# A change to a kernel

A Trainium2 kernel in raw Bass. Each change is traced through the code before it is run; then its result is given, and at the end why.

## The inputs

From the reference program:

~~~python
D_MODEL = 1024
BATCH = 1
SEQ = 256
DEPTH = 1
CHUNK = 64
EPS = 1e-6
GLA_HEADS = 4
GLA_DK = 128
GLA_DV = 128
GLA_LOWRANK = 16
GLA_TAU = 16.0
GLA_QK = GLA_HEADS * GLA_DK
GLA_V = GLA_HEADS * GLA_DV
SGU_GROUPS = 4
SGU_GROUP_DIM = 128
SGU_BLOCK = 128
SGU_W = SGU_GROUPS * SGU_GROUP_DIM
PEER_HEADS = 8
PEER_DKEY = 256
PEER_NKEYS = 128
PEER_TOPK = 16
PEER_EXPERTS = PEER_NKEYS * PEER_NKEYS
PEER_TOKEN_BLOCK = 128
IN_COLS = (GLA_QK, GLA_QK, GLA_V, GLA_V, GLA_LOWRANK, SGU_W, SGU_W, D_MODEL, D_MODEL)
IN_WIDTH = sum(IN_COLS)
ATTN_HEADS = 8
ATTN_QK_DIM = 32
ATTN_V_DIM = 2 * ATTN_QK_DIM
ATTN_WIDTH = ATTN_HEADS * ATTN_V_DIM
Q_BLOCK = 128
SSM_HEADS = 16
SSM_HEAD_DIM = 64
SSM_WIDTH = SSM_HEADS * SSM_HEAD_DIM
SSM_GROUPS = 2
SSM_HEADS_PER_GROUP = SSM_HEADS // SSM_GROUPS
SSM_STATE = 128
CONV_WIDTH = 4
CHUNK_2 = 128
MIX_WIDTH = ATTN_WIDTH + SSM_WIDTH
D_FF = 2816
Q_COLS = ATTN_HEADS * 2 * ATTN_QK_DIM
K_COLS = ATTN_HEADS * 2 * ATTN_QK_DIM
def setup_inputs(seed=0):
    out = dict(first_inputs(seed))
    for name, value in second_inputs(seed + 1).items():
        if name != "x":
            out[name + "_2"] = value
    return out
def setup_inputs(seed=0):
    import zlib
    import numpy as np
    out = dict(_drawn_inputs(seed))
    spreads = {}
    factors = {'gla_norm_g': 7.925,
     'sgu_ln_g': 11.824,
     'sgu_ln_b': 11.82,
     'sgu_b': 8.311,
     'lambda_q1_2': 8.0,
     'lambda_k1_2': 6.248,
     'lambda_k2_2': 45.925,
     'attn_subln_g_2': 3.068,
     'conv_b_2': 3.429,
     'ffn2_post_g_2': 3.571,
     'norm2_g': 2.829}
    for name, (base, spread) in spreads.items():
        noise = np.random.default_rng([zlib.crc32(name.encode()), seed]).standard_normal(out[name].shape)
        drawn = base * np.exp(spread * noise) if base else spread * noise
        out[name] = __import__('jax').numpy.asarray(drawn.astype(out[name].dtype))
    for name, factor in factors.items():
        out[name] = (out[name] * factor).astype(out[name].dtype)
    return out
~~~

## The kernel

This version passes the check below. Parts that the changes do not touch are left out, as marked.

~~~python
import math
from contextlib import ExitStack
import concourse.bass as bass
from concourse import mybir
P = 128
T, D = 256, 1024
NT, NK = T // P, D // P
RING = 3
PART = 1024
ITEM = 2 * PART
NBUF = 3
EPS = 1e-6
# ... lines 13 to 20 left out
NF = FF // P
AT_H, AT_D, AT_V = 8, 32, 64
LAMBDA_INIT = 0.8 - 0.6 * math.exp(0.0)
SSM_H, SSM_G, SSM_P = 16, 2, 64
# ... lines 25 to 63 left out
def _part(main=None, other=None):
    global _parts, _counted
    if main is None and other is None:
        _counted += 1
        PART_END[_parts] = ("part_used", _counted)
    else:
        PART_END[_parts] = other or ("main", main)
    _parts += 1
# ... lines 72 to 75 left out
def _by_feature(a, b, wa, wb):
    _part(), _part(main=a), _use((a, wa)), _part(), _part(main=b), _use((b, wb))
def _by_token(a, b, who):
    _part(), _part(), _part(), _part(main=b), _use((a, who), (b, who))
_use(("alr", "dve"))
_by_feature("q0", "q1", "dve", "dve")
_use(("z0", "dve"), ("z1", "dve"))
_by_token("k0", "k1", "dve")
_by_token("v0", "v1", "dve")
_use(("d0", "act"), ("d1", "act"), ("tot", "act"))
_by_token("r0", "r1", "act")
_by_token("su0", "su1", "act")
_use(*[(f"kv{n}", "dve") for n in range(4)])
_by_token("sv0", "sv1", "act")
_use(*[(n, "dve") for n in ("oe0", "oo0", "oe1", "oo1")])
_by_token("ga00", "ga01", "act")
_by_token("ga10", "ga11", "act")
_use(("mx0", "dve"), ("mx1", "dve"))
_by_token("gb00", "gb01", "act")
_by_token("gb10", "gb11", "act")
assert _parts == S_WA
def _wide(name, count, order=range(4)):
    for _ in range(count - 1):
        _part()
    _part(main=f"{name}3")
    _use(*[(f"{name}{i}", "dve") for i in order])
BY_HALF = (0, 2, 1, 3)
_wide("pa", 4)
_wide("pb", 4, BY_HALF)
_by_token("ho0", "ho1", "dve")
_by_token("ho2", "ho3", "dve")
assert _parts == S_WQ
for _h in range(8):
    _part(), _part(main=f"wq{_h}"), _use((f"wq{_h}", "act"))
    if _h:
        _use((f"sc{_h - 1}", "act"))
_use(("sc7", "act"))
assert _parts == S_EXP
for _n in range(EARLY):
    _part(other=("h_done", _n + 1))
for _n in range(EARLY):
    _part(other=("a_used", _n + 1))
assert _parts == S_LATE and BESIDE % FOUR == 0 and EARLY % UN == 0 and (P - 2 - EARLY) % UN == 0
_part(other=("h_done", EARLY + 1)), _part(other=("h_done", EARLY + 2))
for _n in range(EARLY, P - 2):
    _part(other=("h_done", _n + 3)), _part(other=("a_used", _n + 1))
_part(other=("a_used", P - 1)), _part(main="ex3")
_use(*[(f"ex{i}", "dve") for i in BY_HALF])
# ... lines 124 to 134 stand in the diff
FFA_COUNT = _counted
_feed_forward(0, "fa")
_use(("dt", "dve"))
for _j in range(3):
    _by_feature(f"xb{2 * _j}", f"xb{2 * _j + 1}", "dve", "dve")
_by_feature("aq0", "aq1", "dve", "dve")
_use(("cum", "act"), *[(f"ss{i}", "act") for i in range(4)], ("cb", "dve"))
_by_feature("ak0", "ak1", "dve", "dve")
_use(*[(f"ss{i}", "act") for i in range(4, 8)])
for _r in range(4):
    _use(*[(f"at{i}", "dve") for i in range(4 * _r, 4 * _r + 4)])
    _part(main="av1" if _r == 3 else None)
_use(("av0", "act"), ("av1", "act"))
_by_token("zz0", "zz1", "act")
_use(("yd0", "dve"), ("yd1", "dve"), ("st0", "act"), ("st1", "act"))
_by_token("zz2", "zz3", "act")
_use(("yo0", "dve"), ("yo1", "dve"), ("ao0", "dve"), ("ao1", "dve"), ("yd2", "dve"), ("yd3", "dve"))
assert _parts == S_WM
_wide("wm", 12)
assert _parts == S_FFB
FFB_COUNT = _counted
_feed_forward(NF, "fb")
assert _parts == S_END
MAIN_AT = {name: i for i, (name, _) in enumerate(MAIN)}
OWN_BANK = {"av0": 4, "av1": 5, "wm0": 4, "wm1": 5}
MAIN_BANK, _n = [], 0
for _name, _ in MAIN:
    MAIN_BANK.append(OWN_BANK.get(_name, _n % 4))
    _n += _name not in OWN_BANK
I_G, I_PRE = EXP0 + FIRST // 2, EXP0 + EARLY // 2
def ring_of(n, turn, two, three):
    if n < two:
        return n % turn
    if n < three:
        return (two + (n - two) % 2) % turn
    return (two + (n - three)) % turn
PART_BUF = [ring_of(p, NBUF, S_G, S_PRE) for p in range(S_END)]
ITEM_SLOT = [ring_of(i, RING, I_G, I_PRE) for i in range(ITEMS)]
SPARE_BUF, SPARE_SLOT = (S_G + 2) % NBUF, (I_G + 2) % RING
def before_in(ring, n):
    return next((m for m in range(n - 1, -1, -1) if ring[m] == ring[n]), None)
T_PART = {"n1": -3, "ya": S_WA - 9, "yb": S_WA, "mg": S_WO - 1, "n2": S_WQ - 1, "idx": S_G - 2,
          "ffa": S_FFA - 2, "mix": S_MIX - 2, "dtt": S_MIX + 1, "xs": S_AK - 1, "bm": S_AK - 1, "pt": S_WM - 1, "att": S_WM - 1,
          "ssm": S_WM + 2, "ffb": S_FFB - 2}
# ... lines 179 to 199 left out
def program(nc, x, panels1, experts, ffa, panels2, ffb, cols, conv_cols, w_low, w_gate_up, w_sgu, k12, w_dt,
# ... lines 201 to 209 left out
    with ctx:
# ... lines 211 to 215 left out
        whi = sb("whi", [P, NBUF, PART], f32r)
        wlo = sb("wlo", [P, NBUF, PART], f32r)
# ... lines 218 to 277 left out
        WB1 = cut(NBUF * PART // 2).bitcast(bf16).rearrange("p (b n) -> p b n", b=NBUF)
# ... lines 279 to 308 left out
        YOFF = cut(D)
# ... lines 310 to 313 left out
        WD = cut(NK, SSM_H)
# ... lines 315 to 319 left out
        AMAX, ASUM = cut(16, 2), cut(16, 2)
# ... lines 321 to 334 left out
        HID, HAf = sel[:, 0:2], sel[:, 2]
        RSB, RSB2 = YOFF[:, 0:T], prf[:, 0:T]
# ... lines 337 to 347 left out
        dve_step, act_step, dve_hidden = sem("dve_step"), sem("act_step"), sem("dve_hidden")
# ... lines 349 to 368 left out
        gu_done, silu_done, fa_ready, fa_used = sem("gu_done"), sem("silu_done"), sem("fa_ready"), sem("fa_used")
# ... lines 370 to 414 left out
        def half(item, h):
            return raw[:, ITEM_SLOT[item], PART * h:PART * h + PART]
# ... lines 417 to 421 left out
        def wait_part_used(eng, p):
# ... lines 423 to 425 left out
            else:
                eng.wait_ge({"part_used": part_used, "h_done": h_done, "a_used": a_used, "gu_done": gu_done,
                             "fa_used": fa_used}[kind], n)
# ... lines 429 to 544 left out
        def _(pe):
            def transposes(stage, srcs, norm=None, waits=None, pieces=None, scales=None):
                for j in range((len(srcs) + 3) // 4):
# ... lines 548 to 551 left out
                    for n, (q, s) in enumerate(four[0::2] + four[1::2]):
# ... lines 553 to 556 left out
                        if scales is None:
                            last = pe.transpose(t_bank(stage, j)[:, P * q:P * q + P], s, ident[:, :])
                        else:
                            last = pe.matmul(t_bank(stage, j)[:, P * q:P * q + P], s, scales[:, q % 2, :], start=True,
                                             stop=True)
                    last.then_inc(t_done, 1)
            def tile_transposes(stage, src, arrive, scales=None):
# ... lines 564 to 566 left out
                for tt in range(NT):
                    for j in range(pairs):
                        arrive(tt, j // 2)
                        for q in range(2):
                            c = slice(P * (2 * q + tt), P * (2 * q + tt) + P)
                            k = 2 * j + q
                            if scales is None:
                                last = pe.transpose(t_bank(stage, j)[:, c], src[:, tt, P * k:P * k + P], ident[:, :])
                            else:
                                last = pe.matmul(t_bank(stage, j)[:, c], src[:, tt, P * k:P * k + P], scales[:, tt, :],
# ... lines 577 to 630 left out
            def last_two(outs, parts, acts, used, arrive=None):
# ... lines 632 to 636 left out
                v_part(outs, parts[0], acts[0], False, False, (3,))[-1].then_inc(used, 1)
# ... lines 638 to 779 left out
            tile_transposes("n2", X, lambda tt, hf: pe.wait_ge(norm_out, tt + 1), scales=DG)
# ... lines 781 to 874 left out
                for s in range(UN):
                    output(i * UN + s, S_PRE + s, i * UN + (S_PRE + s + 1), s % 2)
            for b in range(2):
                pe.wait_ge(part_lo, S_LATE + b + 1)
                hidden_wide(S_LATE + b, b)
            with pe.Fori(0, (P - 2 - EARLY) // UN, 1) as i:
                for s in range(UN):
                    expert(i * UN + (EARLY + s), S_LATE + 2 + 2 * s, s % 2)
            output(P - 2, S_EXP + 2 * P - 2, S_EXP + 2 * P - 1, 0)
            output(P - 1, S_EXP + 2 * P - 1, S_EXP + 2 * P, 1, stop=True)
            def feed_forward(s0, base, outs):
                fb = base
                def scales():
                    pe.wait_ge(rs_ready, 4 if base else 2)
                    spread_scales(1, bank(outs[3]))
                def gate_up(f, p, lo, b, wait_bank=True, spread=False):
                    if spread and base:
                        scales()
                    pe.wait_ge(part_lo, lo)
                    if wait_bank:
                        pe.wait_ge(fa_ready, f + (fb - 1))
                    u_wide(ps[:, 6 - 2 * b], p).then_inc(part_used, 1)
                    if spread and not base:
                        scales()
                    pe.wait_ge(part_lo, lo + 1)
                    u_wide(ps[:, 7 - 2 * b], p + 1).then_inc(gu_done, 1)
                def down(f, p, lo, b, start=False, stop=False):
                    pe.wait_ge(part_lo, lo)
                    pe.wait_ge(fa_ready, f + (fb + 1))
                    last = v_part([bank(name) for name in outs], p, hidden_acts(b), start, stop)
                    if stop:
                        for ins in last:
                            ins.then_inc(main_done, 1)
                    else:
                        last[-1].then_inc(fa_used, 1)
                for name in outs:
                    claim(pe, name)
                gate_up(0, s0, s0 + 1, 0, wait_bank=base > 0)
                def chunk(f, s, start=False):
                    gate_up(f + 1, s0 + 2 + 3 * s, f * 3 + (s0 + 3), (s + 1) % 2, wait_bank=not start,
                            spread=start)
                    down(f, s0 + 4 + 3 * s, f * 3 + (s0 + 5), s % 2, start=start)
                for f in range(2):
                    chunk(f, f, start=(f == 0))
# ... lines 919 to 929 stand in the diff
                        pe.wait_ge(fa_first, 2 if base else 1)
                    else:
                        pe.wait_ge(fa_ready, NF + fb)
                pe.wait_ge(part_lo, s0 + 3 * NF - 1)
                pe.wait_ge(fa_ready, NF - 1 + fb)
                last_two([bank(name) for name in outs], (s0 + 3 * NF - 2, s0 + 3 * NF - 1), (hidden_acts(0), hidden_acts(1)),
                         fa_used, last_hidden)
            transposes("ffa", tiles(X, NK), pieces=lambda n: read_out(pe, f"ex{BY_HALF[n]}"))
            new_stream("ffa")
            feed_forward(S_FFA, 0, [f"fa{i}" for i in range(4)])
            tile_transposes("mix", X, lambda tt, hf: pe.wait_ge(x_piece, 2 * tt + hf + 1))
            new_stream("mix")
            pe.wait_ge(small_split, 2)
            claim(pe, "dt")
            for k in range(NK):
                chunk_in(k)
                c = slice(SSM_H * k, SSM_H * k + P)
                last = products(bank("dt")[:, 0:T], (HAh[:, 0, c], HAl[:, 0, c]),
                                (XTh[:, k], XTl[:, k], XTh[:, k]), False, k == 0, k == NK - 1)
            last.then_inc(main_done, 1)
            claim(pe, "xb0")
            claim(pe, "xb2")
            for c in range(2):
                pe.wait_ge(part_lo, S_XB + c + 1)
                u_part(bank("xb0")[:, T * c:T * c + T], S_XB + c).then_inc(main_done if c else part_used, 1)
                if c == 0:
                    pe.wait_ge(rs_ready, 3)
                    spread_scales(1, bank("xb2"))
            read_out(pe, "dt")
            t_claim(pe, "dtt", 0)
            for tt in range(NT):
                last = pe.transpose(t_bank("dtt", 0)[:, SSM_H * tt:SSM_H * tt + SSM_H],
                                    DTT[0:SSM_H, P * tt:P * tt + P], ident[0:SSM_H, 0:SSM_H])
            last.then_inc(t_done, 1)
            for j in range(1, 6):
                by_feature([f"xb{j}"], S_XB + 2 * j)
            by_feature(["aq0", "aq1"], S_AQ)
            transposes("xs", [XBC[:, k, P * tt:P * tt + P] for k in range(8) for tt in range(NT)],
                       waits=lambda j: (conv_silu, j + 1))
            pe.wait_ge(conv_silu, 5)
            transposes("bm", [XBC[:, 8 + g, 0:P] for g in range(2)])
            pe.wait_ge(ad_ready, 1)
            pe.wait_ge(pool_const2, 9)
            claim(pe, "cum")
# ... lines 974 to 1056 left out
        def _(act):
            steps = [0]
            parts = [0]
            def split_to(p):
                for q in range(parts[0], p + 1):
                    round_part(act, q)
                parts[0] = max(parts[0], p + 1)
# ... lines 1064 to 1077 left out
            def link(ins):
                steps[0] += 1
                ins.then_inc(act_step, 1)
                act.wait_ge(act_step, steps[0])
# ... lines 1082 to 1232 left out
            def gate_scale(g, b):
                act.wait_ge(hot_ready, g + 1)
                for j in range(BY_ACT):
                    last = act.activation(ONE2[:, b, j, :], ONE2[:, b, j, :], ACT.Copy,
                                          scale=gT[:, bass.ds(g * ONES + j, 1)])
                last.then_inc(one_scaled, 1)
# ... lines 1239 to 1245 left out
            gate_scale(0, 0)
            split_to(S_G + 1)
            for g in range(1, FOUR):
# ... lines 1249 to 1251 left out
                gate_scale(g, g % 2)
            with act.Fori(1, BESIDE // FOUR, 1) as i:
                for s in range(FOUR):
# ... lines 1255 to 1260 left out
                    gate_scale(g, s % 2)
# ... lines 1262 to 1265 left out
            def expert_gelu(n, b):
                act.wait_ge(h_sum, n + (1 - EARLY))
                act.activation(HID[:, b, :], HID[:, b, :], ACT.Gelu_apprx_tanh).then_inc(gelu_done, 1)
# ... lines 1269 to 1294 left out
            warm_root(1)
            split_to(S_FFA + 1)
            stream_hi("ffa")
            split_to(S_FFA + 2)
            norm_squares(2, tiles, [lambda: read_out(act, "ex1"), lambda: read_out(act, "ex3")])
            norm_squares(3, [XN2[:, tt, :] for tt in range(NT)], [lambda: act.wait_ge(yf_ready, 1), lambda: act.wait_ge(yf_ready, 2)])
            norm_roots(2)
            split_to(S_FFA + 3)
            norm_roots(3)
            def mixing_loads():
                act.dma_start(PG, row_post[1:2, :].broadcast_to([P, D])).then_inc(post_in, 16)
                act.dma_start(WD, w_dt).then_inc(mix_in, 16)
                act.dma_start(CONV, conv_cols).then_inc(mix_in, 16)
                act.dma_start(SMALL, row_small.rearrange("(o a) n -> o a n", o=1).broadcast_to([P, 3, SSM_H]))\
                   .then_inc(mix_in, 16)
                act.dma_start(LAM, row_lam.rearrange("(o a) n -> o a n", o=1).broadcast_to([P, 4, AT_D]))\
                   .then_inc(mix_in, 16)
            def feed_forward(s0, base):
                def silu(f, b):
                    act.wait_ge(gate_sum, f + (base + 1))
                    act.activation(HID[:, b, :], HID[:, b, :], ACT.Silu).then_inc(silu_done, 1)
                used = NF - 1 if base else 0
                counted = FFB_COUNT if base else FFA_COUNT
                split_to(s0 + 4)
                silu(0, 0)
                split_to(s0 + 7)
                silu(1, 1)
                if base:
                    act.dma_start(PG, row_post[3:4, :].broadcast_to([P, D])).then_inc(post_in, 16)
                else:
                    mixing_loads()
                with act.Fori(1, NF // 2 - 2, 1) as i:
                    for s in range(2):
                        f, p = i * 2 + s, s0 + 2 + 3 * s
                        for j in range(3):
                            q = p + j
                            wait_loaded(act, item_of(q), i * 16)
                            if j == 0:
                                act.wait_ge(part_used, f + (counted + 1))
                            elif j == 1:
                                act.wait_ge(gu_done, f + (base + 1))
                            else:
                                act.wait_ge(fa_used, f + used)
                            act.activation(whi[:, buf(q), :], half(item_of(q), q % 2), ACT.Copy)\
# ... lines 1339 to 1352 stand in the diff
            products_of = lambda name: ([bank(f"{name}{i}") for i in range(4)],
                                        [lambda i=i: arrived(act, f"{name}{i}") for i in range(4)])
            warm_root(2)
            tile_stats(4, *products_of("fa"))
            split_to(S_MIX + 1)
            stream_hi("mix")
            norm_stats(5, tiles, [lambda: act.wait_ge(x_half, 2), lambda: act.wait_ge(x_new, 4)])
            act.dma_start(PG, row_post[2:3, :].broadcast_to([P, D])).then_inc(post_in, 16)
            def conv_first(j):
                split_to(S_XB + 2 * j + 4)
                read_out(act, f"xb{j}")
                for c in range(2 * j, 2 * j + 2):
                    last = act.activation(XBC[:, c, :], XRAW[:, c, CONVW - 1:], ACT.Identity,
                                          scale=CONV[:, c, CONVW - 1:CONVW], bias=CONV[:, c, CONVW:CONVW + 1])
                last.then_inc(conv_begun, 1)
            def conv_act(j):
                act.wait_ge(conv_out, j + 1)
                act.activation(XBC[:, 2 * j:2 * j + 2, :], XBC[:, 2 * j:2 * j + 2, :], ACT.Silu).then_inc(conv_silu, 1)
            def to_tokens(j):
                turned_pair("xs", j)
                b = t_bank("xs", j).rearrange("p (k t n) -> p t k n", k=2, t=NT)
                dst = XS[:, :, T * j:T * j + T].rearrange("p t (k n) -> p t k n", k=2)
                act.activation(dst, b, ACT.Copy).then_inc(t_read[(T_AT["xs"] + j) % 2], 1)
            conv_first(0)
            act.wait_ge(dt_abs, 1)
            link(act.activation(DU, DU, ACT.Exp, scale=-1.0))
            act.activation(SMALL[:, 1, :], SMALL[:, 1, :], ACT.Exp)
            act.wait_ge(lam_sum, 1)
            act.activation(LS[:, 2:4], LS[:, 0:2], ACT.Exp).then_inc(lam_exp, 1)
            act.activation(DU, DU, ACT.Ln, bias=1.0).then_inc(dt_ln, 1)
            conv_first(1)
            for j in range(2, 6):
                conv_first(j)
                conv_act(j - 2)
            conv_act(4)
            split_to(S_AQ + 3)
            conv_act(5)
            for j in range(4):
                to_tokens(j)
            turned_pair("bm", 0)
            act.activation(BM, t_bank("bm", 0)[:, 0:2 * P].rearrange("p (g n) -> p g n", g=2), ACT.Copy)\
               .then_inc(t_read[T_AT["bm"] % 2], 1)
            b = take("cum")
            read_done(act.activation(ECUM, b[:, 0:3 * SSM_H].rearrange("p (a h) -> p a h", a=3), ACT.Exp))
# ... lines 1397 to 1463 left out
        def _(dve):
            steps = [0]
            parts = [0]
            def split_to(p):
                for q in range(parts[0], p + 1):
                    if not pooled(q):
                        rest_part(dve, q)
                parts[0] = max(parts[0], p + 1)
# ... lines 1472 to 1485 left out
            def link(ins):
                steps[0] += 1
                ins.then_inc(dve_step, 1)
                dve.wait_ge(dve_step, steps[0])
# ... lines 1490 to 1565 left out
            def small_parts(src, n):
                w = src.rearrange("p k c -> p (k c)").unsqueeze(1).broadcast_to([P, n, P])
                hi, lo = (part[:, 0, 0:P * n].rearrange("p (a c) -> p a c", a=n) for part in (HAh, HAl))
                link(dve.tensor_copy(hi, w))
                dve.tensor_tensor(lo, w, hi.bitcast(f32), ALU.subtract).then_inc(small_split, 1)
# ... lines 1571 to 1573 left out
            small_parts(WL, 2)
# ... lines 1575 to 1785 left out
            def one_hots(g, b, first=False):
                hots(ONE2[:, b, 0:BY_ACT, :], i2T, g, BY_ACT).then_inc(hot_ready, 1)
                hots(ONE1[b], i1T, g, ONES)
                if not first:
# ... lines 1790 to 1797 left out
            for g in range(FOUR):
# ... lines 1799 to 1801 left out
                one_hots(g, g % 2, first=g == 0)
# ... lines 1803 to 1826 left out
            def early_hidden(n, b, wait_used=True, tile=slice(0, T)):
                if wait_used:
                    dve.wait_ge(a_used, n - 1)
                dve.tensor_copy(HAh[:, b, tile], G[:, n, tile]).then_inc(dve_hidden, 1)
                dve.wait_ge(dve_hidden, n + 1)
# ... lines 1832 to 1844 left out
            def hidden_sum(n, b):
                dve.wait_ge(h_done, n + 1)
                dve.tensor_reduce(HID[:, b, :], ps[:, 4 + b].rearrange("p (a t) -> p t a", a=2), AX, ALU.add)\
                   .then_inc(h_sum, 1)
            def expert_gate(n, b):
                dve.wait_ge(gelu_done, n + 1)
                dve.wait_ge(a_ready, n)
                dve.tensor_tensor(HAf, HID[:, b, :], G[:, n, :], ALU.mult).then_inc(dve_hidden, 1)
                dve.wait_ge(dve_hidden, n * 2 + (1 - EARLY))
                dve.wait_ge(a_used, n - 1)
                dve.tensor_copy(HAh[:, b, :], HAf).then_inc(dve_hidden, 1)
                dve.wait_ge(dve_hidden, n * 2 + (2 - EARLY))
                dve.tensor_tensor(HAl[:, b, :], HAf, HAh[:, b, :].bitcast(f32), ALU.subtract).then_inc(a_ready, 1)
# ... lines 1858 to 1863 left out
                split_to(S_EXP + 3 + 2 * n)
            with dve.Fori(1, (P - 2 - EARLY) // UN, 1) as i:
                for s in range(UN):
                    n, p = i * UN + (EARLY + s), S_LATE + 2 + 2 * s
                    for j in range(2):
                        dve.wait_ge(part_hi, n * 2 + (S_EXP + 3 + j))
                        dve.tensor_tensor(wlo[:, buf(p + j), :], half(item_of(p), j),
                                          whi[:, buf(p + j), :].bitcast(f32), ALU.subtract).then_inc(part_lo, 1)
                        if j == 0:
                            hidden_sum(n + 1, (s + 1) % 2)
                            expert_gate(n, s % 2)
            parts[0] = S_EXP + 2 * P - 2
            split_to(S_EXP + 2 * P - 2)
            hidden_sum(P - 1, 1)
            expert_gate(P - 2, 0)
            split_to(S_EXP + 2 * P - 1)
            expert_gate(P - 1, 1)
            split_to(S_FFA)
            for i in BY_HALF:
                tt, hf = i // 2, i % 2
                b = arrived(dve, f"ex{i}")
                xp = X[:, tt, 512 * hf:512 * hf + 512]
                read_done(dve.tensor_tensor(xp, xp, b, ALU.add))
            read_out(dve, "ex3")
            dve.sem_inc(x_new, 1)
            split_to(S_FFA + 1)
            stream_lo("ffa")
            split_to(S_FFA + 2)
            dve.wait_ge(final_in, 16)
            for tt in range(NT):
                dve.tensor_tensor(XN2[:, tt, :], X[:, tt, :], FG, ALU.mult).then_inc(yf_ready, 1)
            def first_scales():
                norm_root(2)
                mean, first, second = nst[:, 1, 4:6], nst[:, 0, 8:10], nst[:, 1, 8:10]
                link(dve.tensor_tensor(mean, first, first, ALU.mult))
                dve.wait_ge(norm_sq, sum(NORM_PARTS[:4]))
                dve.tensor_tensor(mean, mean, nst[:, 1, 0:2], ALU.mult).then_inc(norm_ms, 1)
                norm_root(3)
                dve.tensor_tensor(second, second, first, ALU.mult).then_inc(rs_ready, 1)
            def feed_forward(s0, base):
                used = NF - 1 if base else 0
                def hidden_step(f, n):
                    dve.wait_ge(dve_hidden, f * 5 + (2 * P + 5 * base - EARLY + n))
                def gate_reduce(f, b):
                    dve.wait_ge(gu_done, f + (base + 1))
                    dve.tensor_reduce(HID[:, b, :], ps[:, 6 - 2 * b].rearrange("p (a t) -> p t a", a=2), AX, ALU.add)\
                       .then_inc(dve_hidden, 1)
                def gate_scale(f, b, scales=RSB):
                    hidden_step(f, 1)
                    dve.tensor_tensor(HID[:, b, :], HID[:, b, :], scales, ALU.mult).then_inc(gate_sum, 1)
                def gate_add(f, b):
                    gate_reduce(f, b)
                    gate_scale(f, b)
                def up_reduce(f, b, wait_used=True):
                    if wait_used or f or base:
# ... lines 1919 to 1930 stand in the diff
                    dve.tensor_copy(HAh[:, b, :], HAf).then_inc(dve_hidden, 1)
# ... lines 1932 to 1955 stand in the diff
                       .then_inc(fa_ready, 1)
                split_to(s0 + 2)
                if base:
                    norm_root(7)
                    dve.sem_inc(rs_ready, 1)
                    split_to(s0 + 3)
                gate_reduce(0, 0)
                up_reduce(0, 0, wait_used=False)
                if not base:
                    first_scales()
                    split_to(s0 + 3)
                dve.wait_ge(rs_spread, 4 if base else 2)
                spread = bank("fb3" if base else "fa3")[:, 0:T]
                gate_scale(0, 0, spread)
                link(dve.tensor_copy(RSB, spread))
                up_scale(0, 0, wait_used=False)
                split_to(s0 + 4)
                if not base:
                    for tt, done in enumerate((x_half, x_new)):
                        dve.tensor_scalar(X[:, tt, :], XN2[:, tt, :], nst[:, 0, 8 + tt:9 + tt], None, ALU.mult)\
                           .then_inc(done, 1)
                split_to(s0 + 5)
                gate_add(1, 1)
                split_to(s0 + 7)
                times_up(1, 1, wait_used=False)
                with dve.Fori(1, NF // 2 - 2, 1) as i:
                    for s in range(2):
                        f, p = i * 2 + s, s0 + 2 + 3 * s
                        for j in range(3):
                            q = p + j
                            dve.wait_ge(part_hi, f * 3 + (s0 + 3 + j))
                            dve.tensor_tensor(wlo[:, buf(q), :], half(item_of(q), q % 2),
                                              whi[:, buf(q), :].bitcast(f32), ALU.subtract).then_inc(part_lo, 1)
                            if j == 0:
                                gate_add(f, s)
                        times_up(f, s)
# ... lines 1992 to 2019 stand in the diff
            split_to(S_XB + 2)
            dve.wait_ge(rs_spread, 3)
            link(dve.tensor_copy(RSB2, bank("xb2")[:, 0:T]))
            dve.wait_ge(mix_in, 16 * 4)
            b = take("dt")
            read_done(dve.tensor_tensor(DTT[0:SSM_H, :], b[0:SSM_H, 0:T], RSB2[0:SSM_H, :], ALU.mult))
            turned_pair("dtt", 0)
            link(dve.tensor_tensor(DT, t_bank("dtt", 0)[:, 0:2 * SSM_H].rearrange("p (t h) -> p t h", t=NT),
                                   SMALL[:, 0, :].unsqueeze(1).broadcast_to([P, NT, SSM_H]), ALU.add))
            dve.sem_inc(t_read[T_AT["dtt"] % 2], 1)
            dve.scalar_tensor_tensor(DU, DT, -1.0, DT, ALU.mult, ALU.max).then_inc(dt_abs, 1)
            link(dve.tensor_scalar(DT, DT, 0.0, None, ALU.max))
            lam = LAM.rearrange("p (a b) n -> p a b n", a=2)
            link(dve.tensor_tensor(lam[:, :, 0, :], lam[:, :, 0, :], lam[:, :, 1, :], ALU.mult))
            dve.tensor_reduce(LS[:, 0:2], lam[:, :, 0, :], AX, ALU.add).then_inc(lam_sum, 1)
            two = RSB2.unsqueeze(1).broadcast_to([P, 2, T])
            def conv_rows(j):
                b = take(f"xb{j}")
                read_done(dve.tensor_tensor(XRAW[:, 2 * j:2 * j + 2, CONVW - 1:], b.rearrange("p (c t) -> p c t", c=2),
                                            two, ALU.mult))
                split_to(S_XB + 2 * j + 4)
            def conv(j):
                read_out(dve, f"xb{j}")
                dve.wait_ge(conv_begun, j + 1)
                for w in range(CONVW - 1):
                    for c in range(2 * j, 2 * j + 2):
                        ins = dve.scalar_tensor_tensor(XBC[:, c, :], XRAW[:, c, w:w + T], CONV[:, c, w:w + 1],
                                                       XBC[:, c, :], ALU.mult, ALU.add)
                    if w < CONVW - 2:
                        link(ins)
                ins.then_inc(conv_out, 1)
            dve.wait_ge(pool_const2, 9)
            conv_rows(0)
            conv(0)
            split_to(S_XB + 5)
            conv_rows(1)
            conv(1)
            split_to(S_XB + 7)
            dve.wait_ge(dt_ln, 1)
            link(dve.tensor_tensor(DT, DT, DU, ALU.add))
            ins = dve.scalar_tensor_tensor(AD, DT, -1.0, SMALL[:, 1, :].unsqueeze(1).broadcast_to([P, NT, SSM_H]),
                                           ALU.mult, ALU.mult)
            ins.then_inc(ad_ready, 1)
            dve.wait_ge(lam_exp, 1)
# ... lines 2064 to 2118 left out
            def normalise(r):
# ... lines 2120 to 2122 left out
                second = ASUM[:, four, :].rearrange("p (h b) t -> p h b t", b=2)[:, :, 1, :]
                link(dve.tensor_scalar(second, second, LS[:, 5:6], None, ALU.mult))
# ... lines 2125 to 2183 left out
            after("yd3")
            link(dve.tensor_tensor(XS[:, 1, :], XS[:, 1, :], YOFF, ALU.add))
            split_to(S_WM + 3)
            dve.tensor_tensor(XS[:, 1, :], XS[:, 1, :], Z[:, 1, :], ALU.mult).then_inc(ssm_gated, 1)
            dve.wait_ge(ssm_sq, 2)
            rs = head_scale(3, 4, 512)
            for g in range(2):
                for tt in range(NT):
                    y = XS[:, tt, 512 * g:512 * g + 512]
                    dve.tensor_scalar(y, y, rs[:, 2 * tt + g:2 * tt + g + 1], None, ALU.mult).then_inc(ssm_y, 1)
            split_to(S_WM + 4)
            stream_lo("ssm")
            split_to(S_FFB)
            post_norm(6, [f"wm{i}" for i in range(4)], 2)
            stream_lo("ffb")
            feed_forward(S_FFB, NF)
            post_norm(8, [f"fb{i}" for i in range(4)], 3)
def kernel(**inputs):
    import numpy as np
    import concourse.bacc as bacc
    from concourse.bass_utils import run_bass_kernel_spmd as run
    a = {k: np.asarray(v) for k, v in inputs.items()}
    def items(parts):
        return parts.reshape(-1, 2, P, PART).transpose(0, 2, 1, 3).reshape(-1, P, ITEM)
    def tok(w):
        return items(w.reshape(4, 2, P, 512).transpose(0, 2, 1, 3).reshape(4, P, PART))
    def feat(w):
        return items(w.reshape(NK, P, 4, P).transpose(2, 1, 0, 3).reshape(4, P, PART))
    def wide(w):
        return items(w.reshape(4, P, D))
    def features(v, n):
        return v.reshape(n, P).T
    w_in = a["w_in"][0]
    at1 = {"q": 0, "k": 512, "v": 1024, "r": 1536, "su": 2064, "sv": 2576, "ga0": 3088, "ga1": 3600, "gb0": 4112,
           "gb1": 4624}
    p1 = [(feat if n == "q" else tok)(w_in[:, c:c + 512]) for n, c in at1.items()]
    p1 += [wide(a["w_branch_a"][0]), wide(a["w_branch_b"][0])]
    p1 += [tok(a["w_out"][0][:, 512 * j:512 * j + 512]) for j in range(2)]
    p1 += [feat(a["peer_wq"][0][:, 512 * j:512 * j + 512]) for j in range(4)]
    u = a["peer_u"][0].reshape(P, P, NK, P).transpose(1, 3, 2, 0).reshape(P, P, PART)
    v = a["peer_v"][0].reshape(P, P, D).transpose(1, 0, 2)
    between = np.stack([u[EARLY + 2:], v[EARLY:-2]], axis=1).reshape(-1, P, PART)
    experts = items(np.concatenate([u[:EARLY], v[:EARLY], u[EARLY:EARLY + 2], between, v[-2:]]))
    def ffn(n):
# ... lines 2228 to 2235 stand in the diff
    p2 += [wide(a["w_out_2"][0][512 * j:512 * j + 512]) for j in range(3)]
    cols = np.concatenate([
        features(a["norm1_g"][0], 8), features(a["norm2_g"][0], 8), features(a["gla_norm_g"][0], 4),
        features(a["ffn1_pre_g_2"][0], 8), features(a["mix_pre_g_2"][0], 8), features(a["ffn2_pre_g_2"][0], 8),
        np.tile(a["attn_subln_g_2"][0], 2)[:, None], features(a["ssm_norm_g_2"][0], 8),
        a["sgu_b"][0].T, features(a["final_g"], 8)], axis=1)
    conv_cols = np.concatenate([a["conv_w_2"][0].reshape(CONVW, XC, P).transpose(2, 1, 0),
                                a["conv_b_2"][0].reshape(XC, P).T[:, :, None]], axis=2)
    arrays = {
        "x": a["x"], "panels1": np.concatenate(p1), "experts": experts, "ffa": ffn(1), "panels2": np.concatenate(p2),
        "ffb": ffn(2), "cols": cols, "conv_cols": conv_cols,
        "w_low": w_in[:, 2048:2064].reshape(NK, P, LOWR).transpose(1, 0, 2),
        "w_gate_up": np.concatenate([a["w_gate_up"][0], a["b_gate"]]),
        "w_sgu": a["sgu_w"][0].transpose(2, 0, 1),
        "k12": np.stack([a["peer_k1"][0].T, a["peer_k2"][0].T], axis=1),
        "w_dt": w2[:, 4096:4112].reshape(NK, P, SSM_H).transpose(1, 0, 2),
        "row_ln": np.concatenate([a["sgu_ln_g"], a["sgu_ln_b"]]),
        "row_post": np.stack([a["final_g"], a["ffn1_post_g_2"][0], a["mix_post_g_2"][0], a["ffn2_post_g_2"][0]]),
        "row_small": np.concatenate([a["dt_bias_2"], a["a_log_2"], a["d_skip_2"]]),
        "row_lam": np.concatenate([a[f"lambda_{n}_2"] for n in ("q1", "k1", "q2", "k2")]),
    }
    arrays = {f"in_{n}": np.ascontiguousarray(v) for n, v in arrays.items()}
    nc = bacc.Bacc("TRN2", target_bir_lowering=False, num_devices=1)
    args = [nc.dram_tensor(n, v.shape, mybir.dt.from_np(v.dtype), kind="ExternalInput").ap()
            for n, v in arrays.items()]
    out = nc.dram_tensor("out", (1, T, D), mybir.dt.float32, kind="ExternalOutput").ap()
    program(nc, *args, out)
    r = run(nc, [arrays], core_ids=[0])
    return r.results[0]["out"]
~~~

## The check

Each version is built for the chip and then run in the instruction-level simulator with its race detector on. The run must end, and the outputs must be finite and agree with the reference within bounds. A version can fail by a data race, a semaphore race, a deadlock, NaN or inf, wrong values, a read of memory that it has not written, or a refusal by the build. The simulator fills memory that was never written with NaN and refuses most reads of bytes that still belong to an earlier tile.

## Change 1, to the kernel above

~~~diff
--- before.py
+++ after.py
@@ -124,11 +124,12 @@
 def _feed_forward(base, last):
     _part(), _part(other=("gu_done", base + 1))
     used = (NF - 1) * (base > 0)
-    for f in range(NF - 3):
+    for f in range(NF - 4):
         _part(), _part(other=("gu_done", base + f + 2)), _part(other=("fa_used", used + f + 1))
-    for f in (NF - 2, NF - 1):
+    for f in range(NF - 3, NF):
         _part(), _part(other=("gu_done", base + f + 1))
-    _part(other=("fa_used", used + NF - 2)), _part(other=("fa_used", used + NF - 1))
+    for f in range(NF - 4, NF - 1):
+        _part(other=("fa_used", used + f + 1))
     _part(main=last + "3")
     _use(*[(f"{last}{i}", "dve") for i in range(4)])
 assert _parts == S_FFA
@@ -919,11 +920,12 @@
                 with pe.Fori(1, (NF - 4) // 2, 1) as i:
                     for s in range(2):
                         chunk(i * 2 + s, s)
-                chunk(NF - 4, 0)
-                for b in range(2):
-                    p = s0 + 3 * NF - 7 + 2 * b
-                    gate_up(NF - 2 + b, p, p + 1, b)
-                down(NF - 3, s0 + 3 * NF - 3, s0 + 3 * NF - 2, 1)
+                for f in range(NF - 3, NF):
+                    p = s0 + 3 * NF - 10 + 2 * (f - NF + 3)
+                    gate_up(f, p, p + 1, f % 2)
+                for f in range(NF - 4, NF - 2):
+                    p = s0 + 3 * NF - 4 + f - NF + 4
+                    down(f, p, p + 1, f % 2)
                 def last_hidden(tt):
                     if tt == 0:
                         pe.wait_ge(part_lo, s0 + 3 * NF)
@@ -1339,14 +1341,15 @@
                                .then_inc(part_hi, 1)
                         silu(f, s)
                 parts[0] = s0 + 3 * NF - 10
-                split_to(s0 + 3 * NF - 8)
+                split_to(s0 + 3 * NF - 9)
                 silu(NF - 4, 0)
-                split_to(s0 + 3 * NF - 6)
+                split_to(s0 + 3 * NF - 7)
                 silu(NF - 3, 1)
-                split_to(s0 + 3 * NF - 3)
+                split_to(s0 + 3 * NF - 4)
                 silu(NF - 2, 0)
+                split_to(s0 + 3 * NF - 2)
+                silu(NF - 1, 1)
                 split_to(s0 + 3 * NF - 1)
-                silu(NF - 1, 1)
                 if not base:
                     split_to(S_MIX)
             feed_forward(S_FFA, 0)
@@ -1919,12 +1922,13 @@
                         dve.wait_ge(fa_ready, f + base)
                     dve.tensor_reduce(HAf, ps[:, 7 - 2 * b].rearrange("p (a t) -> p t a", a=2), AX, ALU.add)\
                        .then_inc(dve_hidden, 1)
-                def up_scale(f, b, wait_used=True):
+                def up_product(f, b):
                     hidden_step(f, 2)
                     dve.tensor_tensor(HAf, HAf, RSB, ALU.mult).then_inc(dve_hidden, 1)
                     hidden_step(f, 3)
                     dve.wait_ge(silu_done, f + (base + 1))
                     dve.tensor_tensor(HAf, HID[:, b, :], HAf, ALU.mult).then_inc(dve_hidden, 1)
+                def up_parts(f, b, wait_used=True):
                     hidden_step(f, 4)
                     if wait_used:
                         dve.wait_ge(fa_used, f + (used - 1))
@@ -1932,24 +1936,22 @@
                     hidden_step(f, 5)
                     dve.tensor_tensor(HAl[:, b, :], HAf, HAh[:, b, :].bitcast(f32), ALU.subtract)\
                        .then_inc(fa_ready, 1)
+                def up_scale(f, b, wait_used=True):
+                    up_product(f, b)
+                    up_parts(f, b, wait_used)
                 def times_up(f, b, wait_used=True):
                     up_reduce(f, b, wait_used)
                     up_scale(f, b, wait_used)
                 def last_times_up(f, b):
                     up_reduce(f, b)
+                    up_product(f, b)
                     split_to(s0 + 3 * NF - 1)
-                    hidden_step(f, 2)
-                    dve.tensor_tensor(HAf, HAf, RSB, ALU.mult).then_inc(dve_hidden, 1)
-                    hidden_step(f, 3)
-                    dve.wait_ge(silu_done, f + (base + 1))
+                    hidden_step(f, 4)
                     dve.wait_ge(fa_used, f + (used - 1))
                     first, second = slice(0, P), slice(P, T)
-                    link(dve.tensor_tensor(HAf[:, first], HID[:, b, first], HAf[:, first], ALU.mult))
                     link(dve.tensor_copy(HAh[:, b, first], HAf[:, first]))
                     dve.tensor_tensor(HAl[:, b, first], HAf[:, first], HAh[:, b, first].bitcast(f32), ALU.subtract)\
                        .then_inc(fa_first, 1)
-                    dve.tensor_tensor(HAf[:, second], HID[:, b, second], HAf[:, second], ALU.mult).then_inc(dve_hidden, 1)
-                    hidden_step(f, 4)
                     dve.tensor_copy(HAh[:, b, second], HAf[:, second]).then_inc(dve_hidden, 1)
                     hidden_step(f, 5)
                     dve.tensor_tensor(HAl[:, b, second], HAf[:, second], HAh[:, b, second].bitcast(f32), ALU.subtract)\
@@ -1992,28 +1994,31 @@
                 parts[0] = s0 + 3 * NF - 10
                 split_to(s0 + 3 * NF - 10)
                 gate_add(NF - 4, 0)
+                split_to(s0 + 3 * NF - 9)
+                times_up(NF - 4, 0)
                 split_to(s0 + 3 * NF - 8)
-                times_up(NF - 4, 0)
+                gate_add(NF - 3, 1)
                 split_to(s0 + 3 * NF - 7)
-                gate_add(NF - 3, 1)
+                times_up(NF - 3, 1)
                 split_to(s0 + 3 * NF - 6)
-                times_up(NF - 3, 1)
-                split_to(s0 + 3 * NF - 4)
                 gate_add(NF - 2, 0)
+                split_to(s0 + 3 * NF - 5)
+                up_reduce(NF - 2, 0)
+                up_product(NF - 2, 0)
                 split_to(s0 + 3 * NF - 3)
-                times_up(NF - 2, 0)
+                gate_add(NF - 1, 1)
                 split_to(s0 + 3 * NF - 2)
-                gate_add(NF - 1, 1)
+                up_parts(NF - 2, 0)
                 last_times_up(NF - 1, 1)
                 if not base:
                     split_to(S_MIX)
             feed_forward(S_FFA, 0)
             dve.wait_ge(mix_in, 16 * 4)
-            dve.wait_ge(fa_used, NF - 1)
-            small_parts(WD, 2)
             dve.wait_ge(x_half, 1)
             dve.wait_ge(x_new, 3)
             post_norm(4, [f"fa{i}" for i in range(4)], 1)
+            dve.wait_ge(fa_used, NF - 1)
+            small_parts(WD, 2)
             stream_lo("mix")
             norm_root(5)
             dve.sem_inc(rs_ready, 1)
@@ -2228,8 +2233,8 @@
         gu = np.stack([a[f"ffn{n}_w_{w}_2"][0].reshape(NK, P, NF, P).transpose(2, 1, 0, 3).reshape(NF, P, PART)
                        for w in ("gate", "up")], axis=1)
         down = a[f"ffn{n}_w_down_2"][0].reshape(NF, 1, P, D)
-        steps = np.concatenate([gu[1:-2], down[:-3]], axis=1).reshape(-1, P, PART)
-        return items(np.concatenate([gu[0], steps, gu[-2], gu[-1], down[-3:, 0]]))
+        steps = np.concatenate([gu[1:-3], down[:-4]], axis=1).reshape(-1, P, PART)
+        return items(np.concatenate([gu[0], steps, gu[-3:].reshape(-1, P, PART), down[-4:, 0]]))
     w2 = a["w_in_2"][0]
     at2 = {"aq": 0, "ak": 512, "av": 1024, "xbc0": 2560, "xbc1": 3072, "xbc2": 3584, "z0": 1536, "z1": 2048}
     p2 = [(feat if n[0] in "xa" and n != "av" else tok)(w2[:, at2[n]:at2[n] + 512]) for n in PANELS2[:8]]
~~~

### Trace

1. The diff, hunk by hunk.
- Part table: the steady group shrinks from NF-3 to NF-4 chunks. Three gate/up pairs follow, then four down parts. Touches `PART_END` and the counts of `gu_done`, `fa_used`, `part_used`.
- PE: `chunk(NF - 4, 0)` goes; gate_up 19, 20, 21, then down 18 and 19. Banks 4 to 7, `part_lo`, `fa_ready`, `fa_used`.
- ACT: the tail's `split_to` limits and `silu` order change (`whi`, `HID`, `part_hi`, `silu_done`).
- DVE helpers: `up_scale` splits into `up_product` and `up_parts`. `last_times_up` now forms the whole product in one piece (`HAf`, `HAh`, `HAl`, `dve_hidden`, `fa_first`).
- DVE tail: new split limits; `gate_add(NF - 1, 1)` moves between `up_product(NF - 2, 0)` and `up_parts(NF - 2, 0)`. `small_parts(WD, 2)` moves behind `post_norm(4, ...)`.
- Host: the `ffn` packing follows the new order.

2. Part table, with NF = 22, offsets from s0. The first pair is 0, 1. Chunks f = 0..17 take g(f+1), u(f+1), d(f) at 2+3f, 3+3f, 4+3f, ending at 55. Then g19 u19 g20 u20 g21 u21 occupy 56..61, and d18 d19 d20 d21 occupy 62..65. The total is 66 = 3*NF. The declared ends for the downs are `used + f + 1` for f = 18..20, and the last is the main product. It is consistent.

3. Host packing. `gu[1:-3]` is gu1..gu18, 18 entries; `down[:-4]` is d0..d17, 18 entries. The concatenation along axis 1 matches. `gu[-3:].reshape(-1, P, PART)` gives six parts, and `down[-4:, 0]` gives four. 2 + 54 + 6 + 4 = 66, an even number for `items`. The order equals step 2.

4. PE indices. The Fori runs i = 1..8, so f = 2..17, and the last chunk does gate_up 18 and down 17. The new loop has p = s0+56, 58, 60 for f = 19, 20, 21. The downs have p = s0+62 for f = 18 and s0+63 for f = 19. `last_two` reads s0+64 and s0+65. All match step 2.

5. Can gate_up overwrite a bank still being reduced? `gate_up(f)` waits `fa_ready >= f + (fb - 1)`. For base 0, f = 21 that is 20, meaning hidden 0..19 are finished, so bank pair b = 1 from f = 19 is free. For f = 20 it is 19, so hidden 18 is finished. The wait closes the question.

6. Do the ring splits wait on something later in the PE queue? With three buffers part p follows p-3.
- 57 follows u18, 58 follows d17, 59 follows g19, 60 follows u19, 61 follows g20, 62 follows u20, 63 follows g21.
- DVE splits 63 before `gate_add(21)`. g21 needs part 60, already split, and `fa_ready` 20, which `times_up(19)` gave.
- 64 follows u21 and 65 follows d18.
The ring therefore does not stop the tail up to part 63.

7. ACT order. It splits to 57 and does silu 18, to 59 and silu 19, then to 62 before silu 20. Part 62 needs u20, which needs part 59 from DVE and `fa_ready` 19. DVE reaches both without silu 20. Then it splits to 64, which needs u21. PE can issue that after `fa_ready` 20 and part 61. Then silu 21 needs `gate_sum` 22. No cycle arises here, provided DVE reaches `gate_sum` 22.

8. DVE counter in the normal order. `hidden_step(f, n)` waits `dve_hidden >= f * 5 + (2 * P + 5 * base - EARLY + n)`. The increments of one f are `gate_reduce`, `up_reduce`, the RSB product, the HID product, and the copy into `HAh`: five. Is the starting value exact, or is there slack? `early_hidden` waits n+1 after its copy, one per early expert. `expert_gate` waits n*2+(2-EARLY) after its second increment, which for n = P-1 is 2P-EARLY. Feed-forward starts exactly there. Call that value C.

9. Run to f = 20, base 0. After hidden 19 the counter is C + 100. `gate_add(20, 0)`: `gate_reduce` makes it C + 101, and step 1 is met. `up_reduce(20, 0)` makes it C + 102. `up_product(20, 0)` waits C + 102, adds one (C + 103), waits that, waits `silu_done` 21, and adds one: C + 104. The fifth increment is the copy in `up_parts`, which has not been issued.

10. Next, `split_to(s0 + 3 * NF - 3)` and `gate_add(NF - 1, 1)`. `gate_reduce(21, 1)` waits `gu_done` 22, which PE can give, and increments to C + 105. `gate_scale(21, 1)` begins with `hidden_step(f, 1)`, which waits 21 * 5 + 1 = C + 106. Who supplies the missing one? The copy of f = 20 is behind this wait on the same DVE queue, inside `up_parts(NF - 2, 0)`. `split_to` increments `part_lo`, not `dve_hidden`, and `link` increments `dve_step`. Before the change `times_up(NF - 2, 0)` had completed all five, so the count reached C + 106. Now it stays at C + 105.

11. Effect elsewhere. `gate_sum` stays at 21, so ACT stays in `silu(21)`. `fa_ready` stays at 20. PE can finish down 18 (`fa_ready` 19) and down 19 (`fa_ready` 20), then `last_two` cannot get hidden 20. Every engine in this chain ends in a wait.

12. `last_times_up` alone: its increments are `up_reduce`, two in `up_product`, and the second-half copy. With `gate_reduce` this is again five. Its first-half copy is linked on `dve_step`. The single HID product is covered by `hidden_step(f, 4)`. That rewrite is sound in itself.

13. The moved `small_parts(WD, 2)` still waits `fa_used >= NF - 1` before writing `HAh`/`HAl`, and it still precedes the PE's `small_split` wait. It would come after the stop in step 10 in any case.

14. Weighing: the indices, packing, banks and ring agree. The absolute count for `hidden_step(21, 1)` does not agree with the new interleaving. DVE waits for an increment that only its own later instruction makes, on every schedule, in the first feed-forward. The forecast is a hang.

Verdict before the run: it deadlocks (chance of passing: 3 in 100).

### Result

The version deadlocked.

~~~text
DeadlockException: Deadlock detected!
simulate(): machine quiescent with 8 timeline(s) still parked — deadlock:
  Core 0: DVE waits for an instruction of its own.
  The program has branches, so an instruction said to be still to come may never run.
  Core 0: DVE is stuck at I-9137 (TensorTensor, kernel.py:1916): dve_hidden (Sem123) is 295 and must be >= 296. DVE I-9142 (TensorCopy, kernel.py:1935) would add 1, but comes 3 instructions after this wait, on the same engine; 44 more instructions would add to it.
  Core 0: SP is stuck at I-327 (DMACopy, kernel.py:463): part_lo (Sem104) is 392 and must be >= 394. DVE I-9139 (TensorTensor, kernel.py:447) would add 1, but comes 1 instruction after I-9137, where DVE is stuck; 69 more instructions would add to it.
  Core 0: PL is stuck at I-9952 (EventSemaphore, just after kernel.py:543): barrier_Pool_Activation_PE_DVE_SP_gather (Sem96) is 0 and must be >= 4. SP I-9949 (Drain, just after kernel.py:496) would add 1, but comes 39 instructions after I-327, where SP is stuck; 3 more instructions would add to it.
  Core 0: PE is stuck at I-3913 (EventSemaphore, just before kernel.py:586): part_lo (Sem104) is 392 and must be >= 393. DVE I-9139 (TensorTensor, kernel.py:447) would add 1, but comes 1 instruction after I-9137, where DVE is stuck; 69 more instructions would add to it.
  Core 0: ACT is stuck at I-6812 (Activation, kernel.py:1317): gate_sum (Sem166) is 21 and must be >= 22. DVE I-9137 (TensorTensor, kernel.py:1916) 
~~~

## Trying a fix

Step 10 of the trace found this: DVE at I-9137 is `gate_scale(21, 1)`, held at `dve_hidden` 295 against 296, and I-9142 is the copy in `up_parts(NF - 2, 0)`. The counts must follow the new order: 295 for this gate, 296 after the copy, where `hidden_step(20, 5)` asks only 295.

~~~diff
--- before.py
+++ after.py
@@ -1912,6 +1912,6 @@
                     dve.tensor_reduce(HID[:, b, :], ps[:, 6 - 2 * b].rearrange("p (a t) -> p t a", a=2), AX, ALU.add)\
                        .then_inc(dve_hidden, 1)
-                def gate_scale(f, b, scales=RSB):
-                    hidden_step(f, 1)
+                def gate_scale(f, b, scales=RSB, ahead=0):
+                    hidden_step(f, 1 - ahead)
                     dve.tensor_tensor(HID[:, b, :], HID[:, b, :], scales, ALU.mult).then_inc(gate_sum, 1)
                 def gate_add(f, b):
@@ -1929,10 +1929,10 @@
                     dve.wait_ge(silu_done, f + (base + 1))
                     dve.tensor_tensor(HAf, HID[:, b, :], HAf, ALU.mult).then_inc(dve_hidden, 1)
-                def up_parts(f, b, wait_used=True):
-                    hidden_step(f, 4)
+                def up_parts(f, b, wait_used=True, ahead=0):
+                    hidden_step(f, 4 + ahead)
                     if wait_used:
                         dve.wait_ge(fa_used, f + (used - 1))
                     dve.tensor_copy(HAh[:, b, :], HAf).then_inc(dve_hidden, 1)
-                    hidden_step(f, 5)
+                    hidden_step(f, 5 + ahead)
                     dve.tensor_tensor(HAl[:, b, :], HAf, HAh[:, b, :].bitcast(f32), ALU.subtract)\
                        .then_inc(fa_ready, 1)
@@ -2007,7 +2007,8 @@
                 up_product(NF - 2, 0)
                 split_to(s0 + 3 * NF - 3)
-                gate_add(NF - 1, 1)
+                gate_reduce(NF - 1, 1)
+                gate_scale(NF - 1, 1, ahead=1)
                 split_to(s0 + 3 * NF - 2)
-                up_parts(NF - 2, 0)
+                up_parts(NF - 2, 0, ahead=1)
                 last_times_up(NF - 1, 1)
                 if not base:
~~~

`gate_scale(21, 1)` now waits for 295, which its own reduce supplies. The copy of chunk 20 raises the count to 296, and the subtract waits for that. `up_reduce(21, 1)` makes 297, so the counts of `last_times_up` fit again, as does the start of the second feed-forward. `up_parts` needs down 18, which PE reaches without hidden 20. The remaining risk is the tail that never ran: the whole-width product, left-out ring waits and the moved `small_parts`. Chance of passing: 86 in 100.

The patched version passed the check.

The run confirms that the new counts let both feed-forwards finish with right values; it was not run on a chip. The patch cures the fault and gives up no part of the change: the last gate stays ahead of `up_parts(NF - 2, 0)`. The `4 + ahead` wait asks for a count that `gate_scale` has already waited for, so it adds no order. No run tested the moved `small_parts` or the whole-width product alone.

## Why change 1 failed

`hidden_step` compares `dve_hidden` with an absolute count, five increments per hidden block, so with its step numbers left unchanged it can be relied on only while the blocks' increments do not interleave. Before the change `times_up(NF - 2, 0)` closed its block before `gate_add(NF - 1, 1)` opened the next, and that order protected both waits.

A chip would hang too (not run): no other engine increments `dve_hidden` in the printed code, and the Trainium skill's page "Debugging Trainium Hangs" lists unsatisfiable semaphore waits as a cause.

The trace in hindsight. The forecast of a hang was right, and step 10 decided it. Step 11 leaves out one detail: PE stops first on `pe.wait_ge(part_lo, s0 + 3 * NF - 1)`, ahead of the wait on hidden 20. The failing run supports step 7, as ACT was parked inside `silu(NF - 1, 1)`, and step 6, as DVE got past `gate_reduce` of block 21. The patched version passed, so the check found no second fault behind the first. That agrees with steps 12 and 13, though it tests neither alone.

To carry over. When a change interleaves two blocks whose waits use absolute counts on one semaphore, recount every wait between the moved instructions: one may become unreachable and a later one may pass too early.
